# Reordering of the split-weight matmuls, one-step deferral of the recurrence's products, and a merged loop over the two output projections

A Trainium2 kernel in Tile, reviewed for correctness before it was run.

## The reference

~~~python
import jax, jax.numpy as jnp
from jax import lax
import numpy as np
D_MODEL = 1024
BATCH = 1
SEQ = 256
DEPTH = 2
CHUNK = 64
SUB_CHUNK = 16
POOL_WIDTH = 512
POOL_GROUPS = 4
POOL_WINDOWS = (2, 4, 8, 16)
POOL_GROUP_DIM = POOL_WIDTH // POOL_GROUPS
HGRN_HEADS = 4
HGRN_EXPAND = 128
HGRN_HEAD_DIM = 128
HGRN_FORGET = HGRN_HEADS * HGRN_EXPAND
HGRN_INPUT = HGRN_HEADS * HGRN_HEAD_DIM
N_BRANCHES = 2
D_IN = POOL_WIDTH + 2 * HGRN_FORGET + 2 * HGRN_INPUT + N_BRANCHES * D_MODEL
D_FF = 2816
EPS = 1e-6
kernel_name = 'hybrid_pool_hgrn2_macaron_encoder'
def rmsnorm(x, g):
    xf = x.astype(jnp.float32)
    y = xf * lax.rsqrt(jnp.mean(xf * xf, axis=-1, keepdims=True) + EPS)
    return (y * g.astype(jnp.float32)).astype(x.dtype)
def swiglu(x, w_gate, w_up, w_down):
    return (jax.nn.silu(x @ w_gate) * (x @ w_up)) @ w_down
def causal_pool_mixer(u, pool_w, pool_scale):
    b_, s_, _ = u.shape
    ug = u.reshape(b_, s_, POOL_GROUPS, POOL_GROUP_DIM)
    cs = jnp.cumsum(ug.astype(jnp.float32), axis=1)
    cs = jnp.pad(cs, ((0, 0), (1, 0), (0, 0), (0, 0)))
    pos = jnp.arange(1, s_ + 1)
    means = []
    for g, w in enumerate(POOL_WINDOWS):
        lo = jnp.maximum(pos - w, 0)
        window_sum = cs[:, 1:, g] - cs[:, lo, g]
        count = (pos - lo).astype(jnp.float32)
        means.append(window_sum / count[None, :, None])
    pooled = jnp.stack(means, axis=2).astype(u.dtype)
    mixed = jnp.einsum('bsgc,gcd->bsgd', pooled - ug, pool_w)
    return mixed.reshape(b_, s_, POOL_WIDTH) * pool_scale
def hgrn2_chunkwise(q, k, v, log_f):
    b_, h_, s_, dk = q.shape
    dv = v.shape[-1]
    n = s_ // CHUNK
    ns = CHUNK // SUB_CHUNK
    qc = q.reshape(b_, h_, n, CHUNK, dk)
    kc = k.reshape(b_, h_, n, CHUNK, dk)
    vc = v.reshape(b_, h_, n, CHUNK, dv)
    b = jnp.cumsum(log_f.reshape(b_, h_, n, CHUNK, dk), axis=3)
    b_last = b[:, :, :, -1]
    k_to_end = kc * jnp.exp(b_last[:, :, :, None] - b)
    u_chunk = jnp.einsum('bhnck,bhncv->bhnkv', k_to_end, vc)
    decay = jnp.exp(b_last)
    def step(state, inp):
        d, u = inp
        return d[..., None] * state + u, state
    s0 = jnp.zeros((b_, h_, dk, dv), q.dtype)
    _, s_prev = lax.scan(step, s0, (jnp.moveaxis(decay, 2, 0), jnp.moveaxis(u_chunk, 2, 0)))
    s_prev = jnp.moveaxis(s_prev, 0, 2)
    o_state = jnp.einsum('bhnck,bhnkv->bhncv', qc * jnp.exp(b), s_prev)
    bs = b.reshape(b_, h_, n, ns, SUB_CHUNK, dk)
    qs = qc.reshape(b_, h_, n, ns, SUB_CHUNK, dk)
    ks = kc.reshape(b_, h_, n, ns, SUB_CHUNK, dk)
    vs = vc.reshape(b_, h_, n, ns, SUB_CHUNK, dv)
    b_ref = jnp.concatenate([jnp.zeros_like(bs[:, :, :, :1, -1]), bs[:, :, :, :-1, -1]], axis=3)
    q_ref = qs * jnp.exp(bs - b_ref[..., None, :])
    sub_id = jnp.arange(CHUNK) // SUB_CHUNK
    earlier = sub_id[None, :] < jnp.arange(ns)[:, None]
    k_exp = jnp.where(earlier[:, :, None],
                      b_ref[:, :, :, :, None, :] - b[:, :, :, None, :, :], -jnp.inf)
    k_ref = kc[:, :, :, None] * jnp.exp(k_exp)
    a_cross = jnp.einsum('bhnitk,bhnisk->bhnits', q_ref, k_ref)
    o_cross = jnp.einsum('bhnits,bhnsv->bhnitv', a_cross, vc)
    tril = jnp.tril(jnp.ones((SUB_CHUNK, SUB_CHUNK), bool))
    rel = jnp.where(tril[:, :, None], bs[..., :, None, :] - bs[..., None, :, :], -jnp.inf)
    a_diag = jnp.sum(qs[..., :, None, :] * ks[..., None, :, :] * jnp.exp(rel), axis=-1)
    o_diag = jnp.einsum('bhnits,bhnisv->bhnitv', a_diag, vs)
    o = o_state + (o_cross + o_diag).reshape(b_, h_, n, CHUNK, dv)
    return o.reshape(b_, h_, s_, dv)
def hybrid_mixer(h, w_in, pool_w, pool_scale, lb, hgrn_norm, w_pool_proj, w_hgrn_proj, w_out):
    b_, s_, _ = h.shape
    z = h @ w_in
    splits = [POOL_WIDTH, POOL_WIDTH + HGRN_FORGET, POOL_WIDTH + 2 * HGRN_FORGET,
              POOL_WIDTH + 2 * HGRN_FORGET + HGRN_INPUT, POOL_WIDTH + 2 * HGRN_FORGET + 2 * HGRN_INPUT]
    u_pool, q_pre, f_pre, i_in, og, gates = jnp.split(z, splits, axis=-1)
    pool_out = causal_pool_mixer(u_pool, pool_w, pool_scale)
    def heads(t, d):
        return t.reshape(b_, s_, HGRN_HEADS, d).transpose(0, 2, 1, 3).astype(jnp.float32)
    fz = heads(f_pre, HGRN_EXPAND)
    lbh = lb.astype(jnp.float32).reshape(HGRN_HEADS, 1, HGRN_EXPAND)
    log_f = jnp.logaddexp(jnp.log(lbh), jnp.log1p(-lbh) + jax.nn.log_sigmoid(fz))
    k = (1.0 - lbh) * jax.nn.sigmoid(-fz)
    q = jax.nn.silu(heads(q_pre, HGRN_EXPAND))
    v = heads(i_in, HGRN_HEAD_DIM)
    o = hgrn2_chunkwise(q, k, v, log_f)
    o = o * lax.rsqrt(jnp.mean(o * o, axis=-1, keepdims=True) + EPS)
    o = o.transpose(0, 2, 1, 3).reshape(b_, s_, HGRN_INPUT) * hgrn_norm.astype(jnp.float32)
    hgrn_out = (o * jax.nn.silu(og.astype(jnp.float32))).astype(h.dtype)
    g = jax.nn.sigmoid(gates).reshape(b_, s_, N_BRANCHES, D_MODEL)
    merged = g[:, :, 0] * (pool_out @ w_pool_proj) + g[:, :, 1] * (hgrn_out @ w_hgrn_proj)
    return merged @ w_out
def setup_inputs(seed: int = 0) -> dict:
    key = jax.random.key(seed)
    ks = jax.random.split(key, 20)
    def nrm(k, shape, fan_in):
        return jax.random.normal(k, shape, jnp.float32) * fan_in ** -0.5
    def gain(k, shape):
        return 1.0 + 0.05 * jax.random.normal(k, shape, jnp.float32)
    L, D = DEPTH, D_MODEL
    return {
        'x': jax.random.normal(ks[0], (BATCH, SEQ, D), jnp.float32),
        'ffn1_norm': gain(ks[1], (L, D)),
        'ffn1_w_gate': nrm(ks[2], (L, D, D_FF), D),
        'ffn1_w_up': nrm(ks[3], (L, D, D_FF), D),
        'ffn1_w_down': nrm(ks[4], (L, D_FF, D), D_FF),
        'mix_norm': gain(ks[5], (L, D)),
        'w_in': nrm(ks[6], (L, D, D_IN), D),
        'pool_w': nrm(ks[7], (L, POOL_GROUPS, POOL_GROUP_DIM, POOL_GROUP_DIM), POOL_GROUP_DIM),
        'pool_scale': gain(ks[8], (L, POOL_WIDTH)),
        'lb_logits': 0.5 * jax.random.normal(ks[9], (L, HGRN_FORGET), jnp.float32),
        'hgrn_norm': gain(ks[10], (L, HGRN_INPUT)),
        'w_pool_proj': nrm(ks[11], (L, POOL_WIDTH, D), POOL_WIDTH),
        'w_hgrn_proj': nrm(ks[12], (L, HGRN_INPUT, D), HGRN_INPUT),
        'w_out': nrm(ks[13], (L, D, D), D),
        'ffn2_norm': gain(ks[14], (L, D)),
        'ffn2_w_gate': nrm(ks[15], (L, D, D_FF), D),
        'ffn2_w_up': nrm(ks[16], (L, D, D_FF), D),
        'ffn2_w_down': nrm(ks[17], (L, D_FF, D), D_FF),
        'final_norm': gain(ks[18], (D,)),
    }
def reference(x, ffn1_norm, ffn1_w_gate, ffn1_w_up, ffn1_w_down, mix_norm, w_in, pool_w,
              pool_scale, lb_logits, hgrn_norm, w_pool_proj, w_hgrn_proj, w_out,
              ffn2_norm, ffn2_w_gate, ffn2_w_up, ffn2_w_down, final_norm):
    lb_all = jnp.cumsum(jax.nn.softmax(lb_logits.astype(jnp.float32), axis=0), axis=0)
    lb_all = lb_all - lb_all[:1]
    for l in range(DEPTH):
        x = x + 0.5 * swiglu(rmsnorm(x, ffn1_norm[l]), ffn1_w_gate[l], ffn1_w_up[l], ffn1_w_down[l])
        h = rmsnorm(x, mix_norm[l])
        x = x + hybrid_mixer(h, w_in[l], pool_w[l], pool_scale[l], lb_all[l], hgrn_norm[l],
                             w_pool_proj[l], w_hgrn_proj[l], w_out[l])
        x = x + 0.5 * swiglu(rmsnorm(x, ffn2_norm[l]), ffn2_w_gate[l], ffn2_w_up[l], ffn2_w_down[l])
    return rmsnorm(x, final_norm)
_drawn_inputs = setup_inputs
def setup_inputs(seed=0):
    import zlib
    import numpy as np
    out = dict(_drawn_inputs(seed))
    spreads = {}
    factors = {'lb_logits': 4.219, 'hgrn_norm': 2.951, 'ffn2_norm': 2.734}
    for name, (base, spread) in spreads.items():
        noise = np.random.default_rng([zlib.crc32(name.encode()), seed]).standard_normal(out[name].shape)
        drawn = base * np.exp(spread * noise) if base else spread * noise
        out[name] = __import__('jax').numpy.asarray(drawn.astype(out[name].dtype))
    for name, factor in factors.items():
        out[name] = (out[name] * factor).astype(out[name].dtype)
    return out
~~~

## The kernel before

This version passed the check below.

~~~python
from contextlib import ExitStack
import numpy as np
import concourse.bacc as bacc
import concourse.bass as bass
import concourse.tile as tile
from concourse import mybir
from concourse.bass_utils import run_bass_kernel_spmd
F32 = mybir.dt.float32
F32R = mybir.dt.float32r
U32 = mybir.dt.uint32
AF = mybir.ActivationFunctionType
ALU = mybir.AluOpType
AX = mybir.AxisListType
PSUM = bass.MemoryType.PSUM
P = 128
L = 2
D = 1024
S = 256
DFF = 2816
KD = D // P
KF = DFF // P
NH = 4
CH = 2048
HALF = KF // 2 * P
EPS = 1e-6
WINDOWS = (2, 4, 8, 16)
PAD = 16
LEVELS = (1, 2, 4, 8, 16, 32, 64)
C_F1, C_MIX, C_F2, C_FIN = 0, 16, 32, 48
C_PS, C_HN, C_LB = 56, 64, 72
NVEC = 80
C_ID, C_M05, NCST = 0, 128, 136
C_CNT, C_MSK, NTAB = 0, 64, 64 + 64 * len(LEVELS)
URGENT = 300
FIRST, EARLY = 2, 6
WARM = 9
def _constants():
    c = np.zeros((P, NCST), np.float32)
    c[:, C_ID:C_ID + P] = np.eye(P)
    c[:, C_M05:C_M05 + 8] = -0.5
    t = np.zeros((P, NTAB), np.float32)
    for g, w in enumerate(WINDOWS):
        t[:, C_CNT + 16 * g:C_CNT + 16 * g + 16] = 1.0 / np.minimum(np.arange(16) + 1, w)
    s = np.arange(P)
    for i, n in enumerate(LEVELS):
        for col in range(64):
            b = col // n
            t[:, C_MSK + 64 * i + col] = (s // (2 * n) == b) & (s % (2 * n) < n)
    return c, t
def _body(ctx, tc, a, out):
    nc = tc.nc
    const = ctx.enter_context(tc.tile_pool(name="const", bufs=1))
    wpool = ctx.enter_context(tc.tile_pool(name="wpool", bufs=3))
    act = ctx.enter_context(tc.tile_pool(name="act", bufs=1))
    tmp = ctx.enter_context(tc.tile_pool(name="tmp", bufs=2))
    pmm = ctx.enter_context(tc.tile_pool(name="pmm", bufs=5, space=PSUM))
    pgr = ctx.enter_context(tc.tile_pool(name="pgr", bufs=2, space=PSUM))
    psm = ctx.enter_context(tc.tile_pool(name="psm", bufs=1, space=PSUM))
    mm = nc.tensor.matmul
    tt = nc.vector.tensor_tensor
    stream = []
    for l in range(L):
        def ffn_chunks(f):
            for m in range(KF):
                stream.append(((f, l, "gu", m), a["gu"][l * 2 + f, m], CH))
            for j in range(KD):
                for h in range(2):
                    stream.append(((f, l, "dn", j, h), a["dn"][l * 2 + f, j][:, h * HALF:(h + 1) * HALF], HALF))
        ffn_chunks(0)
        for i in (0, 1):
            stream.append((("f", l, i), a["wi"][l, i], CH))
        def token_chunks(name, b):
            for i in (0, 1):
                stream.append(((name, l, i), a["wt"][l, b, i], CH))
        token_chunks("v", 0)
        for i in (2, 3, 4, 5):
            stream.append((("qu"[(i - 2) // 2], l, i % 2), a["wi"][l, i], CH))
        token_chunks("og", 1)
        for b in range(4):
            token_chunks(f"gate{b}", 2 + b)
        for name in ("pp", "hp"):
            for i in range(2):
                stream.append(((name, l, i), a[name][l, i], CH))
        for i in range(4):
            stream.append((("wo", l, i), a["wo"][l, i], CH))
        ffn_chunks(1)
    made = {}
    at = [0]
    def chunk():
        key, src, n = stream[at[0]]
        raw = wpool.tile([P, CH], F32, tag="raw", name=f"raw{at[0]}", bufs=4)
        hi = wpool.tile([P, CH], F32R, tag="hi", name=f"hi{at[0]}")
        lo = wpool.tile([P, CH], F32R, tag="lo", name=f"lo{at[0]}")
        made[key] = (hi, lo)
        at[0] += 1
        return src, n, raw, hi, lo
    def parts(raw, hi, lo, sl):
        nc.scalar.copy(out=hi[:, sl], in_=raw[:, sl])
        tt(out=lo[:, sl], in0=raw[:, sl], in1=hi[:, sl].bitcast(F32), op=ALU.subtract)
    def prepare(upto):
        while at[0] < min(upto, len(stream)):
            src, n, raw, hi, lo = chunk()
            early = at[0] <= EARLY
            w = -(-n // (2 * P)) * P
            if not early:
                nc.sync.dma_start(out=raw[:, :n], in_=src)
            for c in range(0, n, w):
                sl = slice(c, min(c + w, n))
                if early:
                    nc.sync.dma_start(out=raw[:, sl], in_=src[:, sl])
                parts(raw, hi, lo, sl)
    def prepare_first():
        chunks = [chunk() for _ in range(FIRST)]
        for q in range(4):
            js = slice(2 * q, 2 * q + 2)
            sl = slice(q * CH // 4, (q + 1) * CH // 4)
            for i, (src, _, raw, hi, lo) in enumerate(chunks):
                nc.sync.dma_start(out=raw[:, sl], in_=src[:, sl])
                parts(raw, hi, lo, sl)
                if i == 0:
                    nc.sync.dma_start(out=xT[:, js], in_=a["x"][:, js])
                    for j in (2 * q, 2 * q + 1):
                        scaled(j, C_F1)
    def weights(key):
        i = next(n for n, s in enumerate(stream) if s[0] == key)
        prepare(i + 3)
        return made.pop(key)
    def mm3(ps, w, sl, x, start, stop, skip=False):
        wh, wl = w
        mm(ps, wh[:, sl], x[:, 0], start=start, stop=False, skip_group_check=skip)
        mm(ps, wh[:, sl], x[:, 1], start=False, stop=False, skip_group_check=skip)
        mm(ps, wl[:, sl], x[:, 0], start=False, stop=stop, skip_group_check=skip)
    def mm_wide(ps, w, sl, x, start, stop):
        wh, wl = w
        mm(ps, wh[:, sl], x, start=start, stop=False)
        mm(ps[:, 0], wl[:, sl], x[:, 0], start=False, stop=stop)
    def pair(w):
        pss = [pmm.tile([P, 2, S], F32, tag="mm", name="ps") for _ in range(2)]
        for k in range(KD):
            for g in range(2):
                c = (k * 2 + g) * P
                mm_wide(pss[g], w, slice(c, c + P), xs(k), k == 0, k == KD - 1)
        return pss
    def pair_sum(pss):
        z = tmp.tile([P, 2, S], F32, tag="z", name="z")
        zl = tmp.tile([P, 2, S], F32, tag="s1", name="zl")
        for g in range(2):
            nc.scalar.copy(out=zl[:, g], in_=pss[g][:, 1])
            tt(out=z[:, g], in0=pss[g][:, 0], in1=zl[:, g], op=ALU.add)
        return z
    def token_tiles():
        return [pmm.tile([P, 512], F32, tag="mm", name="ps") for _ in range(2)]
    def by_tokens(pss, w, x, ks, nk):
        wh, wl = w
        for i, k in enumerate(ks):
            sl = slice(i * 512, i * 512 + 512)
            for h in range(2):
                th = slice(h * P, h * P + P)
                mm(pss[h], x(k)[:, 0, th], wh[:, sl], start=k == 0, stop=False)
                mm(pss[h], x(k)[:, 0, th], wl[:, sl], start=False, stop=False)
                mm(pss[h], x(k)[:, 1, th], wh[:, sl], start=False, stop=k == nk - 1)
    def urgent():
        return tc.high_priority(offset=URGENT)
    warm = const.tile([P, P], F32, name="warm")
    nc.vector.memset(warm, 0.0)
    ps = pgr.tile([P, P], F32, tag="gr", name="wps")
    for i in range(WARM):
        mm(ps, warm, warm, start=i == 0, stop=i == WARM - 1)
    table = const.tile([P, 1], F32, name="table")
    nc.gpsimd.memset(table, 0.0)
    nc.scalar.activation(table, table, AF.Silu)
    vec = const.tile([P, NVEC], F32, name="vec")
    nc.scalar.dma_start(out=vec, in_=a["vec"])
    xT = act.tile([P, KD, S], F32, name="xT")
    cst = const.tile([P, NCST], F32, name="cst")
    tab = const.tile([P, NTAB], F32, name="tab")
    ident = cst[:, C_ID:C_ID + P]
    xs_ = act.tile([P, KD, 2, S], F32R, name="xs_")
    def xs(k):
        return xs_[:, k]
    def split(out, src):
        nc.scalar.copy(out=out[0], in_=src)
        tt(out=out[1], in0=src, in1=out[0].bitcast(F32), op=ALU.subtract)
    def scaled(j, gain):
        g = vec[:, gain + j:gain + j + 1]
        nc.scalar.mul(out=xs_[:, j, 0], in_=xT[:, j], mul=g)
        nc.vector.scalar_tensor_tensor(
            out=xs_[:, j, 1], in0=xT[:, j], scalar=g, in1=xs_[:, j, 0].bitcast(F32), op0=ALU.mult, op1=ALU.subtract)
    class Squares:
        def __init__(self, apart=False):
            self.apart = apart
            self.acc = tmp.tile([P, S], F32, tag="acc", name="acc", bufs=1)
            self.parts = [self.acc]
        def add(self, j, pool=False):
            if j == 0:
                sq = self.acc
            else:
                sq = tmp.tile([P, S], F32, tag="sq", name="sq")
            if pool:
                nc.gpsimd.tensor_mul(out=sq, in0=xT[:, j], in1=xT[:, j])
            else:
                nc.scalar.square(out=sq, in_=xT[:, j])
            if j == KD - 1 and self.apart:
                self.parts.append(sq)
            elif j:
                nc.gpsimd.tensor_add(out=self.acc, in0=self.acc, in1=sq)
    def rsqrt_of(total, n, count):
        v = tmp.tile([P, 8], F32, tag="var", name="var")
        r = tmp.tile([P, 8], F32, tag="rsq", name="rsq")
        nc.vector.tensor_scalar(
            out=v[:, :n], in0=total, scalar1=1.0 / count, scalar2=EPS, op0=ALU.mult, op1=ALU.add)
        nc.gpsimd.tensor_tensor(out=r[:, :n], in0=v[:, :n], in1=cst[:, C_M05:C_M05 + n], op=ALU.pow)
        return r
    def norm_columns(sq):
        ps = psm.tile([P, 2, 2, P], F32, tag="sm", name="nps")
        n = len(sq.parts)
        for h in range(2):
            for i, t in enumerate(sq.parts):
                nc.tensor.transpose(ps[:, h, i], t[:, h * P:(h + 1) * P], ident)
        total = tmp.tile([P, 2], F32, tag="tot", name="tot")
        nc.vector.reduce_sum(total, ps[:, :, 0:n], AX.XY)
        return rsqrt_of(total, 2, D)
    def along_row(r):
        ps = psm.tile([P, 2, P], F32, tag="sm", name="bps")
        for h in range(2):
            nc.tensor.transpose(ps[:, h], r[:, h:h + 1].broadcast_to([P, P]), ident)
        return ps.rearrange("p a b -> p (a b)")
    def norm_row(r):
        rb = tmp.tile([P, S], F32, tag="rb", name="rb", bufs=1)
        nc.scalar.copy(out=rb, in_=along_row(r))
        return rb
    def bc(rb, n):
        return rb.unsqueeze(1).broadcast_to([P, n, S])
    lbs = const.tile([P, 2, L, 4], F32, name="lbs")
    def lower_bounds():
        lg = [vec[:, C_LB + 4 * l:C_LB + 4 * l + 4] for l in range(L)]
        sm = const.tile([P, 8, 4], F32, name="sm")
        tt(out=sm[:, 0], in0=lg[0], in1=lg[1], op=ALU.max)
        for l in range(L):
            tt(out=sm[:, 1 + l], in0=lg[l], in1=sm[:, 0], op=ALU.subtract)
            nc.scalar.activation(sm[:, 3 + l], sm[:, 1 + l], AF.Exp)
        tt(out=sm[:, 5], in0=sm[:, 3], in1=sm[:, 4], op=ALU.add)
        nc.vector.reciprocal(out=sm[:, 6], in_=sm[:, 5])
        cum = const.tile([P, L, 4], F32, name="cum")
        tt(out=cum[:, 0], in0=sm[:, 3], in1=sm[:, 6], op=ALU.mult)
        tt(out=sm[:, 7], in0=sm[:, 4], in1=sm[:, 6], op=ALU.mult)
        tt(out=cum[:, 1], in0=cum[:, 0], in1=sm[:, 7], op=ALU.add)
        for l in range(L):
            tt(out=lbs[:, 0, l], in0=cum[:, l], in1=cum[:, 0], op=ALU.subtract)
        nc.vector.tensor_scalar(
            out=lbs[:, 1], in0=lbs[:, 0], scalar1=-1.0, scalar2=1.0, op0=ALU.mult, op1=ALU.add)
    def residual(j, ps, scale, gain, sq):
        with urgent():
            if scale == 1.0:
                tt(out=xT[:, j], in0=ps, in1=xT[:, j], op=ALU.add)
            else:
                nc.vector.scalar_tensor_tensor(
                    out=xT[:, j], in0=ps, scalar=scale, in1=xT[:, j], op0=ALU.mult, op1=ALU.add)
            if gain is None:
                sq.add(j)
                nc.scalar.mul(out=yo[j // 4][:, j % 4], in_=xT[:, j], mul=vec[:, C_FIN + j:C_FIN + j + 1])
            else:
                scaled(j, gain)
                sq.add(j)
    def slots(which, dtype=F32):
        return [act.tile([P, 4, S], dtype, tag=f"b{i}", name=f"b{i}") for i in which]
    pw = []
    def ffn(l, f, sq, gain):
        hs = slots(range(11), F32R)
        def hidden(k):
            return hs[k // 2].rearrange("p (k two) s -> p k two s", two=2)[:, k % 2]
        def gate_up(ms):
            ws = [weights((f, l, "gu", m)) for m in ms]
            pss = [[pmm.tile([P, 2, S], F32, tag="mm", name="ps") for _ in range(2)] for _ in ms]
            for k in range(0, KD, 2):
                for w, ps in zip(ws, pss):
                    for kk in (k, k + 1):
                        for g in range(2):
                            c = (kk * 2 + g) * P
                            mm_wide(ps[g], w, slice(c, c + P), xs(kk), kk == 0, kk == KD - 1)
            return list(zip(ms, pss))
        def evacuate(m, pss):
            z = pair_sum(pss)
            tt(out=z, in0=z, in1=bc(rb, 2), op=ALU.mult)
            s = tmp.tile([P, S], F32, tag="s", name="s")
            gate = nc.scalar.activation(s, z[:, 0], AF.Silu)
            h = tmp.tile([P, S], F32, tag="h", name="h")
            tt(out=h, in0=s, in1=z[:, 1], op=ALU.mult)
            split([hidden(m)[:, 0], hidden(m)[:, 1]], h)
            return gate
        n = FIRST if (l, f) == (0, 0) else 1
        groups = [range(n)] + [[m] for m in range(n, KF)]
        wait = gate_up(groups[0])
        with urgent():
            rc = norm_columns(sq)
        rb = None
        for ms in groups[1:]:
            wait += gate_up(ms)
            if rb is None:
                rb = norm_row(rc)
            for m, ps in wait:
                gate = evacuate(m, ps)
            wait = []
            if (f, m) == (0, 6):
                poolw = act.tile([P, NH, P], F32, tag="poolw", name="poolw")
                nc.sync.dma_start(out=poolw, in_=a["pw"][:, l])
                hnb = act.tile([P, 512], F32, tag="hnb", name="hnb")
                nc.sync.dma_start(out=hnb, in_=a["hnb"][:, l])
                pw.append((poolw, hnb))
            if (l, f, m) == (0, 0, 6):
                with tc.issue_after(gate.ins):
                    lower_bounds()
                nc.sync.dma_start(out=tab, in_=a["tab"])
        sq = Squares(gain is None)
        for j in range(KD):
            ps = pmm.tile([P, 2, S], F32, tag="mm", name="ps")
            wide = gain is not None or j < KD - 1
            for h in range(2):
                w = weights((f, l, "dn", j, h))
                for k in range(KF // 2):
                    kk = h * (KF // 2) + k
                    (mm_wide if wide else mm3)(
                        ps if wide else ps[:, 0], w, slice(k * P, k * P + P), hidden(kk), kk == 0, kk == KF - 1)
            if wide:
                with urgent():
                    nc.vector.scalar_tensor_tensor(
                        out=xT[:, j], in0=ps[:, 1], scalar=0.5, in1=xT[:, j], op0=ALU.mult, op1=ALU.add)
            residual(j, ps[:, 0], 0.5, gain, sq)
        return sq
    def mixer(l, sq, gain):
        big = [P, NH, S]
        kk_, pre, suf, og4 = slots((0, 2, 3, 4))
        og = og4.rearrange("p (h a) b -> p h (a b)", h=2)
        qx = act.tile([P, 2 * NH, 192], F32, tag="qx", name="qx")
        vt = act.tile([P, 2, NH * P], F32, tag="b5", name="vt")
        sg = [t.rearrange("p a b -> p (a b)") for t in slots(range(8, 12))]
        wait = []
        for i in range(2):
            wait.append(pair(weights(("f", l, i))))
            if i == 0:
                with urgent():
                    rc = norm_columns(sq)
        rb = norm_row(rc)
        for i in range(2):
            z = pair_sum(wait[i])
            tt(out=z, in0=z, in1=bc(rb, 2), op=ALU.mult)
            s1 = tmp.tile([P, 2, S], F32, tag="s1", name="s1")
            s2 = tmp.tile([P, 2, S], F32, tag="m", name="s2")
            nc.scalar.activation(s1, z, AF.Sigmoid)
            nc.scalar.activation(s2, z, AF.Sigmoid, scale=-1.0)
            for g in range(2):
                h = 2 * i + g
                lb, ol = lbs[:, 0, l, h:h + 1], lbs[:, 1, l, h:h + 1]
                nc.vector.tensor_scalar(
                    out=pre[:, h], in0=s1[:, g], scalar1=ol, scalar2=lb, op0=ALU.mult, op1=ALU.add)
                nc.vector.tensor_scalar_mul(out=kk_[:, h], in0=s2[:, g], scalar1=ol)
        vps = token_tiles()
        for i in range(2):
            by_tokens(vps, weights(("v", l, i)), xs, range(4 * i, 4 * i + 4), KD)
        for h in range(2):
            nc.scalar.mul(out=vt[:, h], in_=vps[h], mul=rc[:, h:h + 1])
        for i in range(2):
            z = pair_sum(pair(weights(("q", l, i))))
            tt(out=z, in0=z, in1=bc(rb, 2), op=ALU.mult)
            s1 = tmp.tile([P, 2, S], F32, tag="s1", name="s1")
            nc.scalar.activation(s1, z, AF.Sigmoid)
            tt(out=qx[:, 4 * i:4 * i + 4, 0:P], in0=s1.rearrange("p g (b t) -> p (g b) t", b=2),
               in1=z.rearrange("p g (b t) -> p (g b) t", b=2), op=ALU.mult)
        at_ = act.tile([P, 2 * NH, P], F32, tag="b6", name="at_")
        ax = act.tile([P, NH, P], F32, tag="b7", name="ax")
        nc.gpsimd.memset(suf, 1.0)
        def halves(t, n):
            v = t.rearrange("p e (c two n) -> p e c two n", two=2, n=n)
            return v[:, :, :, 0], v[:, :, :, 1]
        def blocks(t):
            return t.rearrange("p h (b t) -> p (h b) t", b=2)
        queries = qx[:, :, 0:P]
        def decayed(n, left, right):
            sl, _ = halves(blocks(suf), n)
            pl, pr = halves(blocks(pre), n)
            if left is not None:
                tt(out=left, in0=halves(blocks(kk_), n)[0], in1=sl, op=ALU.mult)
            tt(out=right, in0=halves(queries, n)[1], in1=pr, op=ALU.mult)
            shp = list(pl.shape)
            nc.gpsimd.tensor_tensor(out=sl, in0=sl, in1=pr[:, :, :, n - 1:n].broadcast_to(shp), op=ALU.mult)
            nc.gpsimd.tensor_tensor(out=pr, in0=pr, in1=pl[:, :, :, n - 1:n].broadcast_to(shp), op=ALU.mult)
        def keep(e, n, ps, rows):
            i = LEVELS.index(n)
            mk = tab[0:rows, C_MSK + 64 * i:C_MSK + 64 * i + 64].bitcast(U32)
            k = e.stop - e.start
            nc.vector.copy_predicated(
                out=halves(at_[0:rows, e], n)[1],
                mask=mk.rearrange("p (c n) -> p c n", n=n).unsqueeze(1).broadcast_to([rows, k, 64 // n, n]),
                data=ps.rearrange("p e (c n) -> p e c n", n=n))
        def first_level():
            decayed(1, None, qx[:, :, P:].rearrange("p e (c n) -> p e c n", n=1))
            for q in range(NH):
                ps = pgr.tile([P, 2, 192], F32, tag="gr", name="gps")
                for g in range(2):
                    mm(ps[:, g], blocks(kk_)[:, 2 * q + g], qx[:, 2 * q + g], start=g == 0, stop=True,
                       skip_group_check=True)
                e = slice(2 * q, 2 * q + 2)
                tt(out=at_[:, e], in0=ps[:, :, 0:P], in1=ident.unsqueeze(1).broadcast_to([P, 2, P]), op=ALU.mult)
                keep(e, 1, ps[:, :, P:], P)
        def level(n):
            m = tmp.tile([P, 2 * NH, P], F32, tag="m", name="m")
            decayed(n, *halves(m, n))
            rows = P - n
            ps = pgr.tile([P, 2 * NH, 64], F32, tag="gr", name="gps")
            for e in range(2 * NH):
                mm(ps[0:rows, e], m[:, e, 0:rows], halves(m, n)[1][:, e], start=e == 0, stop=True,
                   skip_group_check=True)
            if n < 64:
                keep(slice(0, 2 * NH), n, ps[0:rows], rows)
            else:
                nc.scalar.copy(out=at_[0:64, :, 64:], in_=ps[0:64])
        def across():
            m = tmp.tile([P, 2 * NH, P], F32, tag="m", name="m")
            ml, mr = m[:, 0:NH], m[:, NH:]
            tt(out=ml, in0=kk_[:, :, 0:P], in1=suf[:, :, 0:P], op=ALU.mult)
            tt(out=mr, in0=queries.rearrange("p (h b) t -> p h b t", b=2)[:, :, 1], in1=pre[:, :, P:], op=ALU.mult)
            ps = pgr.tile([P, NH, P], F32, tag="gr", name="gps")
            for h in range(NH):
                mm(ps[:, h], ml[:, h], mr[:, h], start=h == 0, stop=True, skip_group_check=True)
            nc.scalar.copy(out=ax, in_=ps)
        up = act.tile([P, NH, PAD + S], F32, tag="up", name="up")
        nc.gpsimd.memset(up[:, :, 0:PAD], 0.0)
        phl = slots((12, 13), F32R)
        def part(t, h):
            return t[h // 2].rearrange("p (two h) s -> p two h s", two=2)[:, :, h % 2]
        def pool_in(i):
            z = pair_sum(pair(weights(("u", l, i))))
            tt(out=up[:, 2 * i:2 * i + 2, PAD:], in0=z, in1=bc(rb, 2), op=ALU.mult)
        def pool_group(g):
            w = WINDOWS[g]
            cur, sh = up[:, g], 1
            while sh < w:
                nx = tmp.tile([P, PAD + S], F32, tag="win", name="win")
                lo = 2 * sh - 1
                nc.gpsimd.tensor_add(out=nx[:, lo:], in0=cur[:, lo:], in1=cur[:, lo - sh:PAD + S - sh])
                cur, sh = nx, 2 * sh
            d = tmp.tile([P, S], F32, tag="pd", name="pd")
            nc.gpsimd.tensor_mul(
                out=d[:, 0:16], in0=cur[:, PAD:PAD + 16], in1=tab[:, C_CNT + 16 * g:C_CNT + 16 * g + 16])
            nc.gpsimd.tensor_tensor(out=d[:, 0:16], in0=d[:, 0:16], in1=up[:, g, PAD:PAD + 16], op=ALU.subtract)
            nc.vector.scalar_tensor_tensor(
                out=d[:, 16:], in0=cur[:, PAD + 16:], scalar=1.0 / w, in1=up[:, g, PAD + 16:],
                op0=ALU.mult, op1=ALU.subtract)
            ps = pgr.tile([P, 512], F32, tag="gr", name="gps")
            mm(ps[:, :S], pw[l][0][:, g], d, start=True, stop=True)
            sc = vec[:, C_PS + 4 * l + g:C_PS + 4 * l + g + 1]
            hl = part(phl, g)
            nc.scalar.mul(out=hl[:, 0], in_=ps[:, :S], mul=sc)
            nc.vector.scalar_tensor_tensor(
                out=hl[:, 1], in0=ps[:, :S], scalar=sc, in1=hl[:, 0].bitcast(F32), op0=ALU.mult, op1=ALU.subtract)
        blocks_ = {}
        def token_step(name, i):
            if i == 0:
                blocks_[name] = token_tiles()
            by_tokens(blocks_[name], weights((name, l, i)), xs, range(4 * i, 4 * i + 4), KD)
            return blocks_[name]
        def out_gate(i):
            pss = token_step("og", i)
            if i == 0:
                return
            for h in range(2):
                s1 = tmp.tile([P, 512], F32, tag="s1", name="s1")
                nc.scalar.activation(s1, pss[h], AF.Sigmoid, scale=rc[:, h:h + 1])
                nc.vector.scalar_tensor_tensor(
                    out=og[:, h], in0=pss[h], scalar=rc[:, h:h + 1], in1=s1, op0=ALU.mult, op1=ALU.mult)
                nc.gpsimd.tensor_mul(out=og[:, h], in0=og[:, h], in1=pw[l][1])
        def gate(b, i):
            pss = token_step(f"gate{b}", i)
            if i == 1:
                for h in range(2):
                    nc.scalar.activation(
                        sg[2 * (b // 2) + h][:, 512 * (b % 2):512 * (b % 2) + 512], pss[h], AF.Sigmoid,
                        scale=rc[:, h:h + 1])
        yhl = []
        def outputs():
            osq, ot = slots((0, 1))
            yhl.extend(slots((2, 3), F32R))
            for b in range(2):
                ps = pgr.tile([P, NH, P], F32, tag="gr", name="gps")
                for h in range(NH):
                    vs = slice(h * P, h * P + P)
                    mm(ps[:, h], at_[:, 2 * h + b], vt[:, b, vs], start=h == 0, stop=b == 0, skip_group_check=True)
                    if b:
                        mm(ps[:, h], ax[:, h], vt[:, 0, vs], start=False, stop=True, skip_group_check=True)
                sq2, y = (t.rearrange("p h (b v) -> p h b v", b=2)[:, :, b] for t in (osq, ot))
                nc.scalar.square(out=sq2, in_=ps)
                tt(out=y, in0=ps, in1=og[:, b].rearrange("p (h v) -> p h v", h=NH), op=ALU.mult)
                total = tmp.tile([P, NH], F32, tag="tot", name="tot")
                nc.vector.reduce_sum(total, sq2, AX.X)
                r = rsqrt_of(total, NH, P)
                tt(out=y, in0=y, in1=r[:, 0:NH].unsqueeze(2).broadcast_to([P, NH, P]), op=ALU.mult)
                turned([y[:, h] for h in range(NH)], yhl, b)
        def turned(tiles, to, b):
            ps = pgr.tile([P, NH, P], F32, tag="gr", name="gps")
            for h, t in enumerate(tiles):
                nc.tensor.transpose(ps[:, h], t, ident)
            for i in range(2):
                hl = to[i].rearrange("p (two h) s -> p two h s", two=2)[:, :, :, b * P:b * P + P]
                split([hl[:, 0], hl[:, 1]], ps[:, 2 * i:2 * i + 2])
        steps = [lambda: pool_in(0), lambda: pool_in(1), lambda: out_gate(0), lambda: out_gate(1)]
        steps += [lambda b=b, i=i: gate(b, i) for b in range(4) for i in range(2)]
        recur = [first_level] + [lambda n=n: level(n) for n in LEVELS[1:]] + [across]
        pools = [lambda g=g: pool_group(g) for g in range(NH)]
        for i, st in enumerate(steps):
            with urgent():
                for f in recur[2 * i:2 * i + 2]:
                    f()
                if i == 5:
                    outputs()
            st()
            if 3 <= i < 7:
                pools[i - 3]()
        mg = [t.rearrange("p a b -> p (a b)") for t in slots((0, 1))]
        mhl = slots((4, 5, 6, 7), F32R)
        def merged(k):
            return mhl[k // 2].rearrange("p (two k) s -> p two k s", two=2)[:, :, k % 2]
        for b in range(2):
            cols = slice(512 * b, 512 * b + 512)
            pss = token_tiles()
            by_tokens(pss, weights(("pp", l, b)), lambda k: part(phl, k), range(4), 4)
            for h in range(2):
                tt(out=mg[h][:, cols], in0=pss[h], in1=sg[h][:, cols], op=ALU.mult)
        for b in range(2):
            cols = slice(512 * b, 512 * b + 512)
            pss = token_tiles()
            by_tokens(pss, weights(("hp", l, b)), lambda k: part(yhl, k), range(4), 4)
            with urgent():
                for h in range(2):
                    z = tmp.tile([P, 512], F32, tag="z", name="z")
                    tt(out=z, in0=pss[h], in1=sg[2 + h][:, cols], op=ALU.mult)
                    tt(out=z, in0=z, in1=mg[h][:, cols], op=ALU.add)
                    turned([z[:, j * P:j * P + P] for j in range(4)], mhl[2 * b:2 * b + 2], h)
        sq = Squares()
        for i0 in (0, 2):
            ws = [weights(("wo", l, i)) for i in (i0, i0 + 1)]
            pss = [pmm.tile([P, 2, S], F32, tag="mm", name="ps") for _ in range(4)]
            if i0 == 0:
                order = [(j, k) for ks in (range(4), range(4, 8)) for j in range(4) for k in ks]
            else:
                order = [(j, k) for j in range(4) for k in range(KD)]
            for j, k in order:
                c = ((j % 2) * KD + k) * P
                mm_wide(pss[j], ws[j // 2], slice(c, c + P), merged(k), k == 0, k == KD - 1)
                if k == KD - 1:
                    with urgent():
                        tt(out=xT[:, 2 * i0 + j], in0=pss[j][:, 1], in1=xT[:, 2 * i0 + j], op=ALU.add)
                    residual(2 * i0 + j, pss[j][:, 0], 1.0, gain, sq)
        return sq
    prepare_first()
    nc.scalar.dma_start(out=cst, in_=a["cst"])
    sq = Squares()
    for j in range(KD):
        sq.add(j, pool=True)
    yo = []
    for l in range(L):
        sq = ffn(l, 0, sq, C_MIX + KD * l)
        sq = mixer(l, sq, C_F2 + KD * l)
        if l + 1 == L:
            yo.extend(slots((12, 13)))
        sq = ffn(l, 1, sq, C_F1 + KD * (l + 1) if l + 1 < L else None)
    with urgent():
        rc = norm_columns(sq)
        rb = along_row(rc)
        for q in range(4):
            y = yo[q // 2][:, 2 * (q % 2):2 * (q % 2) + 2]
            tt(out=y, in0=y, in1=bc(rb, 2), op=ALU.mult)
            (nc.sync if q % 2 == 0 else nc.scalar).dma_start(out=out[:, 2 * q:2 * q + 2], in_=y)
def _layout(i):
    f = {k: np.asarray(v) for k, v in i.items()}
    c = np.ascontiguousarray
    def cols(w, k, m):
        return w.reshape(k, P, m, P).transpose(2, 1, 0, 3)
    def pairs(w, k, m):
        return w.reshape(k, P, m // 2, 2, P).transpose(2, 1, 0, 3, 4)
    def wide(w, k):
        return w.reshape(k // 4, 4, P, -1, 512).transpose(3, 0, 2, 1, 4).reshape(-1, k // 4, P, CH)
    gu, dn, wi, wt, pp, hp, wo = [], [], [], [], [], [], []
    for l in range(L):
        for n in ("ffn1", "ffn2"):
            g, u = (cols(f[f"{n}_w_{x}"][l], KD, KF) for x in ("gate", "up"))
            gu.append(np.stack([g, u], 3).reshape(KF, P, CH))
            dn.append(cols(f[f"{n}_w_down"][l], KF, KD).reshape(KD, P, DFF))
        w = f["w_in"][l]
        u, q, fg, v, og = (w[:, 512 * n:512 * n + 512] for n in range(5))
        wi.append(np.concatenate([pairs(x, KD, x.shape[1] // P) for x in (fg, q, u)]).reshape(6, P, CH))
        wt.append(wide(np.concatenate([v, og, w[:, 2560:]], 1), KD))
        for lst, n in ((pp, "w_pool_proj"), (hp, "w_hgrn_proj")):
            lst.append(wide(f[n][l], 4)[:, 0])
        wo.append(cols(f["w_out"][l], KD, KD).reshape(4, 2, P, 1024).transpose(0, 2, 1, 3).reshape(4, P, CH))
    def vec(x):
        return x.reshape(-1, P).T
    return {
        "x": c(f["x"][0].T.reshape(KD, P, S).transpose(1, 0, 2)),
        "gu": c(np.stack(gu)), "dn": c(np.stack(dn)), "wi": c(np.stack(wi)), "wt": c(np.stack(wt)),
        "pp": c(np.stack(pp)), "hp": c(np.stack(hp)), "wo": c(np.stack(wo)),
        "pw": c(f["pool_w"].transpose(2, 0, 1, 3)),
        "vec": c(np.concatenate([vec(f[n]) for n in (
            "ffn1_norm", "mix_norm", "ffn2_norm", "final_norm", "pool_scale", "hgrn_norm", "lb_logits")], 1)),
        "hnb": c(np.broadcast_to(f["hgrn_norm"][None], (P, L, 512))),
        "cst": _constants()[0], "tab": _constants()[1],
    }
def kernel(**inputs):
    arrays = _layout(inputs)
    nc = bacc.Bacc("TRN2", target_bir_lowering=False, num_devices=1)
    a = {n: nc.dram_tensor(f"in_{n}", v.shape, F32, kind="ExternalInput").ap() for n, v in arrays.items()}
    out = nc.dram_tensor("out_x", (P, KD, S), F32, kind="ExternalOutput").ap()
    with tile.TileContext(nc, schedule_with_timeline_sim=True) as tc, ExitStack() as ctx:
        _body(ctx, tc, a, out)
    r = run_bass_kernel_spmd(nc, [{f"in_{n}": v for n, v in arrays.items()}], core_ids=[0])
    got = np.asarray(r.results[0]["out_x"])
    return np.ascontiguousarray(got.transpose(1, 0, 2).reshape(D, S).T).reshape(1, S, D)
~~~

## The change

The change keeps TensorE supplied with ready work. In `wide_run`, all matmuls on the high part of a weight chunk run first and those on the low part follow, so the low part has longer to be computed; token-side matmuls are grouped by token half. Each level of the HGRN recurrence is cut in two: its elementwise decay is issued in one step and its matmuls in the next, with other projections between them. The pool and HGRN projections are interleaved by column half, so that the first half of the merged activations is transposed early for `w_out`.

~~~diff
--- before.py
+++ after.py
@@ -77,10 +77,10 @@
             stream.append((("qu"[(i - 2) // 2], l, i % 2), a["wi"][l, i], CH))
         token_chunks("og", 1)
         for b in range(4):
             token_chunks(f"gate{b}", 2 + b)
-        for name in ("pp", "hp"):
-            for i in range(2):
+        for i in range(2):
+            for name in ("pp", "hp"):
                 stream.append(((name, l, i), a[name][l, i], CH))
         for i in range(4):
             stream.append((("wo", l, i), a["wo"][l, i], CH))
         ffn_chunks(1)
@@ -133,14 +133,17 @@
     def mm_wide(ps, w, sl, x, start, stop):
         wh, wl = w
         mm(ps, wh[:, sl], x, start=start, stop=False)
         mm(ps[:, 0], wl[:, sl], x[:, 0], start=False, stop=stop)
+    def wide_run(w, tiles):
+        wh, wl = w
+        for ps, c, x, start, _ in tiles:
+            mm(ps, wh[:, c:c + P], x, start=start, stop=False)
+        for ps, c, x, _, stop in tiles:
+            mm(ps[:, 0], wl[:, c:c + P], x[:, 0], start=False, stop=stop)
     def pair(w):
         pss = [pmm.tile([P, 2, S], F32, tag="mm", name="ps") for _ in range(2)]
-        for k in range(KD):
-            for g in range(2):
-                c = (k * 2 + g) * P
-                mm_wide(pss[g], w, slice(c, c + P), xs(k), k == 0, k == KD - 1)
+        wide_run(w, [(pss[g], (k * 2 + g) * P, xs(k), k == 0, k == KD - 1) for k in range(KD) for g in range(2)])
         return pss
     def pair_sum(pss):
         z = tmp.tile([P, 2, S], F32, tag="z", name="z")
         zl = tmp.tile([P, 2, S], F32, tag="s1", name="zl")
@@ -151,12 +154,12 @@
     def token_tiles():
         return [pmm.tile([P, 512], F32, tag="mm", name="ps") for _ in range(2)]
     def by_tokens(pss, w, x, ks, nk):
         wh, wl = w
-        for i, k in enumerate(ks):
-            sl = slice(i * 512, i * 512 + 512)
-            for h in range(2):
-                th = slice(h * P, h * P + P)
+        for h in range(2):
+            th = slice(h * P, h * P + P)
+            for i, k in enumerate(ks):
+                sl = slice(i * 512, i * 512 + 512)
                 mm(pss[h], x(k)[:, 0, th], wh[:, sl], start=k == 0, stop=False)
                 mm(pss[h], x(k)[:, 0, th], wl[:, sl], start=False, stop=False)
                 mm(pss[h], x(k)[:, 1, th], wh[:, sl], start=False, stop=k == nk - 1)
     def urgent():
@@ -271,8 +274,12 @@
             return hs[k // 2].rearrange("p (k two) s -> p k two s", two=2)[:, k % 2]
         def gate_up(ms):
             ws = [weights((f, l, "gu", m)) for m in ms]
             pss = [[pmm.tile([P, 2, S], F32, tag="mm", name="ps") for _ in range(2)] for _ in ms]
+            if len(ms) == 1 and ((l, f) != (0, 0) or ms[0] > 5):
+                order = [(k, g) for k in range(KD) for g in range(2)]
+                wide_run(ws[0], [(pss[0][g], (k * 2 + g) * P, xs(k), k == 0, k == KD - 1) for k, g in order])
+                return list(zip(ms, pss))
             for k in range(0, KD, 2):
                 for w, ps in zip(ws, pss):
                     for kk in (k, k + 1):
                         for g in range(2):
@@ -316,12 +323,14 @@
             ps = pmm.tile([P, 2, S], F32, tag="mm", name="ps")
             wide = gain is not None or j < KD - 1
             for h in range(2):
                 w = weights((f, l, "dn", j, h))
-                for k in range(KF // 2):
-                    kk = h * (KF // 2) + k
-                    (mm_wide if wide else mm3)(
-                        ps if wide else ps[:, 0], w, slice(k * P, k * P + P), hidden(kk), kk == 0, kk == KF - 1)
+                kks = [(k, h * (KF // 2) + k) for k in range(KF // 2)]
+                if wide:
+                    wide_run(w, [(ps, k * P, hidden(kk), kk == 0, kk == KF - 1) for k, kk in kks])
+                    continue
+                for k, kk in kks:
+                    mm3(ps[:, 0], w, slice(k * P, k * P + P), hidden(kk), kk == 0, kk == KF - 1)
             if wide:
                 with urgent():
                     nc.vector.scalar_tensor_tensor(
                         out=xT[:, j], in0=ps[:, 1], scalar=0.5, in1=xT[:, j], op0=ALU.mult, op1=ALU.add)
@@ -393,37 +402,44 @@
                 mask=mk.rearrange("p (c n) -> p c n", n=n).unsqueeze(1).broadcast_to([rows, k, 64 // n, n]),
                 data=ps.rearrange("p e (c n) -> p e c n", n=n))
         def first_level():
             decayed(1, None, qx[:, :, P:].rearrange("p e (c n) -> p e c n", n=1))
-            for q in range(NH):
-                ps = pgr.tile([P, 2, 192], F32, tag="gr", name="gps")
-                for g in range(2):
-                    mm(ps[:, g], blocks(kk_)[:, 2 * q + g], qx[:, 2 * q + g], start=g == 0, stop=True,
-                       skip_group_check=True)
-                e = slice(2 * q, 2 * q + 2)
-                tt(out=at_[:, e], in0=ps[:, :, 0:P], in1=ident.unsqueeze(1).broadcast_to([P, 2, P]), op=ALU.mult)
-                keep(e, 1, ps[:, :, P:], P)
+            def products():
+                for q in range(NH):
+                    ps = pgr.tile([P, 2, 192], F32, tag="gr", name="gps")
+                    for g in range(2):
+                        mm(ps[:, g], blocks(kk_)[:, 2 * q + g], qx[:, 2 * q + g], start=g == 0, stop=True,
+                           skip_group_check=True)
+                    e = slice(2 * q, 2 * q + 2)
+                    tt(out=at_[:, e], in0=ps[:, :, 0:P], in1=ident.unsqueeze(1).broadcast_to([P, 2, P]),
+                       op=ALU.mult)
+                    keep(e, 1, ps[:, :, P:], P)
+            return products
         def level(n):
             m = tmp.tile([P, 2 * NH, P], F32, tag="m", name="m")
             decayed(n, *halves(m, n))
             rows = P - n
-            ps = pgr.tile([P, 2 * NH, 64], F32, tag="gr", name="gps")
-            for e in range(2 * NH):
-                mm(ps[0:rows, e], m[:, e, 0:rows], halves(m, n)[1][:, e], start=e == 0, stop=True,
-                   skip_group_check=True)
-            if n < 64:
-                keep(slice(0, 2 * NH), n, ps[0:rows], rows)
-            else:
-                nc.scalar.copy(out=at_[0:64, :, 64:], in_=ps[0:64])
+            def products():
+                ps = pgr.tile([P, 2 * NH, 64], F32, tag="gr", name="gps")
+                for e in range(2 * NH):
+                    mm(ps[0:rows, e], m[:, e, 0:rows], halves(m, n)[1][:, e], start=e == 0, stop=True,
+                       skip_group_check=True)
+                if n < 64:
+                    keep(slice(0, 2 * NH), n, ps[0:rows], rows)
+                else:
+                    nc.scalar.copy(out=at_[0:64, :, 64:], in_=ps[0:64])
+            return products
         def across():
             m = tmp.tile([P, 2 * NH, P], F32, tag="m", name="m")
             ml, mr = m[:, 0:NH], m[:, NH:]
             tt(out=ml, in0=kk_[:, :, 0:P], in1=suf[:, :, 0:P], op=ALU.mult)
             tt(out=mr, in0=queries.rearrange("p (h b) t -> p h b t", b=2)[:, :, 1], in1=pre[:, :, P:], op=ALU.mult)
-            ps = pgr.tile([P, NH, P], F32, tag="gr", name="gps")
-            for h in range(NH):
-                mm(ps[:, h], ml[:, h], mr[:, h], start=h == 0, stop=True, skip_group_check=True)
-            nc.scalar.copy(out=ax, in_=ps)
+            def products():
+                ps = pgr.tile([P, NH, P], F32, tag="gr", name="gps")
+                for h in range(NH):
+                    mm(ps[:, h], ml[:, h], mr[:, h], start=h == 0, stop=True, skip_group_check=True)
+                nc.scalar.copy(out=ax, in_=ps)
+            return products
         up = act.tile([P, NH, PAD + S], F32, tag="up", name="up")
         nc.gpsimd.memset(up[:, :, 0:PAD], 0.0)
         phl = slots((12, 13), F32R)
         def part(t, h):
@@ -505,13 +521,15 @@
         steps = [lambda: pool_in(0), lambda: pool_in(1), lambda: out_gate(0), lambda: out_gate(1)]
         steps += [lambda b=b, i=i: gate(b, i) for b in range(4) for i in range(2)]
         recur = [first_level] + [lambda n=n: level(n) for n in LEVELS[1:]] + [across]
         pools = [lambda g=g: pool_group(g) for g in range(NH)]
+        products = None
         for i, st in enumerate(steps):
             with urgent():
-                for f in recur[2 * i:2 * i + 2]:
-                    f()
-                if i == 5:
+                if products:
+                    products()
+                products = recur[i]() if i < len(recur) else None
+                if i == 9:
                     outputs()
             st()
             if 3 <= i < 7:
                 pools[i - 3]()
@@ -524,10 +542,8 @@
             pss = token_tiles()
             by_tokens(pss, weights(("pp", l, b)), lambda k: part(phl, k), range(4), 4)
             for h in range(2):
                 tt(out=mg[h][:, cols], in0=pss[h], in1=sg[h][:, cols], op=ALU.mult)
-        for b in range(2):
-            cols = slice(512 * b, 512 * b + 512)
             pss = token_tiles()
             by_tokens(pss, weights(("hp", l, b)), lambda k: part(yhl, k), range(4), 4)
             with urgent():
                 for h in range(2):
~~~

## The check

The check is the build for the chip, then a run in the instruction-level simulator with its race detector on. The run must end, and the outputs must be finite and agree with the reference within bounds. The ways it can end:

A. it passes
B. a data race: two accesses to the same memory (SBUF, PSUM or DRAM) that nothing orders, a PSUM bank conflict among them
C. a semaphore race: a wait that different increments can meet, or an increment or clear that is not ordered with a wait and can change what the wait sees
D. deadlock or hang: instructions wait on each other for ever, whether the build finds the cycle, the simulator stops, or the run times out
E. NaN or inf turns up in an output or on the way
F. wrong values: finite, but they differ from the reference by more than the check allows
G. a read of memory that was never written or still holds another tile's data, or an access out of bounds
H. the build refuses the kernel: no space, an operand or instruction that the hardware rules do not allow, or a check of the builder such as low-precision accumulation
I. the chip stops the program with an error

## The review, before the run

**Deferred recurrence.** There are eight `recur` entries (`first_level`, six levels, `across`) and twelve `steps`. Step i runs the products of entry i-1, then the decay of entry i. `across` decays at step 7 and its products run at step 8, where `products` becomes `None`. `outputs()` is called at step 9, so `at_` and `ax` are complete in code order. All three functions return their closure, and each closure of `level` binds its own `m`, `n` and `rows`.

Buffers that live across the deferral:
- `m` has tag "m" with two buffers. Level n's tile is read by `products()` before the next `recur[i]()` allocates, so at most two are live.
- `decayed` updates `pre` and `suf` in place, but deferred products read only `m`, or `kk_` and `qx` for the first level. None of these is rewritten by the step in between (`pool_in(0)` for the first level).
- `qx[:, :, P:]` is filled by `decayed(1, ...)` at step 0 and all 192 columns are read at step 1, so nothing unwritten is read.
- Each two-entry slice of `at_` is written by the first level's `tt` before any predicated copy on that slice.

**Later `outputs()`.** It takes b0 to b3. `kk_`, `pre` and `suf` are last read by the decay of `across` at step 7. `og` is finished at step 3. `mg` (b0, b1) and `mhl` (b4 to b7) are requested after all steps, hence after the last reads of `osq`, `ot`, `og`, `vt`, `at_` and `ax`.

`rc` sits in tag "rsq" with two buffers, while `outputs` needs two more such tiles and the gates still read `rc` up to step 11. The earlier version had the same overlap from step 5. The remaining gates need nothing from `outputs`, so even a strict slot rotation only waits.

**PSUM tiles.** The pools still total 5 + 2 + 1 = 8 banks. "gr" tiles are short-lived. Pool groups at steps 3 to 6 now fall between level products, but neither needs the other's later result. In the merged loop, `pp` and `hp` take two "mm" tiles each, so four fit in five. The `pp` pair waits only for `mg`, and so for `outputs`, which needs no "mm" tile.

**`wide_run`.** The first high matmul on each tile has start and covers the whole bank; the last low matmul has stop. For the down projection, `kk == 0` occurs only in h = 0 and `kk == KF - 1` only in h = 1, so the two halves form one group. In `pair`, g = 0 and g = 1 are separate banks. Offsets `(k * 2 + g) * P` and `k * P` are the old ones. `by_tokens` only exchanges its loops, and starts and stops still come once per bank.

**Least trusted place.** `ps[:, 1]` is now final after the high run, while the low run still writes `ps[:, 0]` in the same bank. `nc.scalar.copy(out=zl[:, g], in_=pss[g][:, 1])` or the DVE add into `xT` would collide if it were ordered only after the last write of its own columns. The Trainium skill's PSUM page says that overlapping accesses of one bank by two engines raise a collision. Tile orders accesses by bank, so the reader waits for the last low matmul. The old code also ended with a low matmul on `ps[:, 0]` after the last write of `ps[:, 1]`, and it passed with the race detector on; only the window is longer.

**Weight stream.** Consumption is now pp0, hp0, pp1, hp1, and the stream is reordered identically. `prepare(i + 3)` against three hi/lo buffers is unchanged. A mismatch here would have threatened a slot deadlock.

**`gate_up`.** For `(l, f) == (0, 0)`, the first group of two and m up to 5 keep the old path. `range(1)[0]` is valid elsewhere, and the returned shape is the same.

**Numerics.** The same products are summed in another order in fp32 PSUM. Masks, splits and scales are untouched. No new SBUF tag or larger tile appears, so space is unchanged.

Chances: A 92%, B 2%, C 0.5%, D 2.5%, E 0.5%, F 1%, G 0.5%, H 0.5%, I 0.5%.

Forecast: A

## The result

The version passed the check. It also gave the right result on a Trainium2 chip.

## Which parts matter

Each of these was run through the same check:

- the change without its part at lines 397 to 404 (from `for q in range(NH):`) of the kernel before: passed the check
- the change without its part at lines 409 to 425 (from `ps = pgr.tile([P, 2 * NH, 64], F32, tag="gr", name="gps")`) of the kernel before: passed the check

## Why

The check passed and a Trainium2 chip gave the right result, so the question is what keeps each moved piece in order.

**Products one step after their decay.** `recur` has eight entries, numbered 0 to 7: `first_level`, six levels, `across`. Step i calls `products()` of entry i-1, then `recur[i]()`. So `across` decays at step 7, and its matmuls and `nc.scalar.copy(out=ax, in_=ps)` come at step 8. `if i == 9:` puts `outputs()` after both.

The old `if i == 5:` would have been the slip. At step 5 the products done reach only entry 4, `level(16)`, and `outputs()` would read an `ax` tile that nothing had written and claim b0 while `kk_` there still had readers to come. Step 7 would still be too early for `ax`; by code order step 8 would do. None of these was run.

**What the delayed matmuls read.** `decayed` changes `pre` and `suf` in place, but no other decay runs between an entry's decay and its products, since step i calls `products()` before `recur[i]()`. Level products read only `m`. First-level products read `kk_` and `qx`, which no later decay writes. Tag "m" has two buffers, and the products of entry i-1 precede the allocation of entry i, so a one-step delay fits.

Each two-entry slice of `at_` is written by the first level's `tt` before a predicated copy touches that slice, and the first level's products run at step 1, those of `level(2)` at step 2.

**The two runs with a part left out.** In the first, `first_level` keeps its matmuls in place and returns `None`, which `if products:` absorbs. In the second, the levels and `across` do so, while the first level stays deferred. Its products at step 1 still come before `level(2)` starts. Both passed, so either half of the deferral can be dropped. Both keep `if i == 9:` and `if products:`, so they do not show what the kernel would do without those lines.

**Accumulation in `wide_run`.** A tile `[P, 2, S]` is 512 fp32, one bank. `start` is true once per bank, on its first high matmul, and the low pass always passes `start=False`. Had the low pass reused `start`, it would have cleared the written-bits over the whole bank part-way through the group. On a chip, that matmul would itself overwrite the partial sum in `ps[:, 0]`, and in the down projection the high run of h = 1 would then also overwrite `ps[:, 1]`: wrong sums. This was not run. In the down projection `kk == 0` falls only in h = 0 and `kk == KF - 1` only in h = 1.

**Reading `ps[:, 1]`.** Its last write is now a whole low pass before the group ends, while the low matmuls still write `ps[:, 0]` of the same bank. The readers have to be ordered by bank, not by column. The version before already ended with a low matmul on `ps[:, 0]` after the last write of `ps[:, 1]`, and passed. The new version passed with the race detector on.

**Merged projection loop.** Stream and loop now both go pp0, hp0, pp1, hp1, which suits the look-ahead of `prepare(i + 3)` over three hi/lo buffers. Three pairs of "mm" tiles would be six against five buffers, but pp0's pair is freed by the `mg` multiply, which waits on nothing later in the loop.

**Not settled.** No run isolates `wide_run`, the `by_tokens` swap or the merged loop. What the old stream order would do under the new loop was not run. The margin to the error bound and the speed are not shown.

## On a chip

A simulator pass leaves open timing that only silicon has: the Trainium skill's page "PSUM — Partial Sum Buffer" reports that colliding bank accesses can return wrong data, near the edge of the overlap even without an error being raised. Here the version was also run on a Trainium2 chip and gave the right result. How many runs that covers is not shown.

## The review in hindsight

The forecast was right. The deciding step was the count of the deferral: "`across` decays at step 7 and its products run at step 8", followed by `outputs()` at step 9. That closed the most exposed place, because `outputs()` both reads `ax` and `at_` and claims the slots of `kk_`, `pre` and `suf`. It also listed what the late products read and found none of it rewritten in between.

It named the early-final `ps[:, 1]` as the place to trust least, and closed it by bank ordering and by the precedent in the earlier version, which is the right comparison.

Two places deserve a second look. "so four fit in five" counts one trip of the merged loop. Across the boundary, pp1 asks for two more, six in all, and the argument needs pp0's pair to be freed by the `mg` multiply, which the review's next sentence covers: "The `pp` pair waits only for `mg`". "A mismatch here would have threatened a slot deadlock" was stated without following the three hi/lo slots, and no run shows it. Neither affects the verdict.

## What to carry to other kernels

When work is split into an early half and a delayed half, count by step where the last delayed half runs, and check that every consumer of its results comes after it and that each slot is reused after the last reader of the tile it held. Check also that nothing that runs between the two halves changes in place a tile that the delayed half reads. When accumulating matmuls that share one `start` are reordered, confirm that the PSUM bank still gets it exactly once and ahead of the others, since on trn2 it clears the written-bits of the whole bank in the quadrants written. A column that becomes final early is still in a busy bank, so a reader on another engine must be ordered against the writes that remain to that bank in the quadrants it reads.
